# A change to a kernel

A Trainium2 kernel in raw Bass. Each change is traced through the code before it is run; then its result is given, and at the end why.

## The inputs

From the reference program:

~~~python
D_MODEL = 1024
BATCH = 1
SEQ = 512
DEPTH = 1
DEC_BATCH = 1
DEC_SEQ = 64
PAST_LEN = 512
CHUNK = 64
SSM_WIDTH = D_MODEL
SSM_GROUP = 16
SSM_GROUPS = SSM_WIDTH // SSM_GROUP
SSM_STATE = 64
N_HEADS = 16
HEAD_DIM = 64
N_KV_HEADS = 4
Q_PER_KV = N_HEADS // N_KV_HEADS
ATT_WIDTH = N_HEADS * HEAD_DIM
KV_WIDTH = N_KV_HEADS * HEAD_DIM
WINDOW = 128
WIN_CHUNKS = WINDOW // CHUNK
N_MEM = 256
X_HEADS = 4
X_HEAD_DIM = D_MODEL // X_HEADS
X_WIDTH = X_HEADS * X_HEAD_DIM
D_FF = 4 * D_MODEL
EPS = 1e-6
NEG_INF = -1e30
OFF_Q = SSM_WIDTH
OFF_K = OFF_Q + ATT_WIDTH
OFF_V = OFF_K + KV_WIDTH
OFF_GS = OFF_V + KV_WIDTH
OFF_GA = OFF_GS + D_MODEL
IN_WIDTH = OFF_GA + D_MODEL
kernel_name = "hybrid_s5_swa_streaming_step"
~~~

The reference program's inputs, by name, type and shape:

~~~text
x_prompt: float32 [1, 512, 1024]
x_sample: float32 [1, 64, 1024]
mem_prompt: float32 [1, 256, 1024]
cache_win_k: float32 [1, 1, 128, 4, 64]
cache_win_v: float32 [1, 1, 128, 4, 64]
state_ssm_re: float32 [1, 1, 64, 64]
state_ssm_im: float32 [1, 1, 64, 64]
cache_mem_k: float32 [1, 1, 256, 4, 256]
cache_mem_v: float32 [1, 1, 256, 4, 256]
norm_mix_pre: float32 [1, 1024]
norm_mix_post: float32 [1, 1024]
w_in: float32 [1, 1024, 4608]
ssm_a_re: float32 [1, 64, 64]
ssm_a_im: float32 [1, 64, 64]
ssm_log_dt: float32 [1, 64]
ssm_b_re: float32 [1, 64, 64, 16]
ssm_b_im: float32 [1, 64, 64, 16]
ssm_c_re: float32 [1, 64, 16, 64]
ssm_c_im: float32 [1, 64, 16, 64]
ssm_d: float32 [1, 1024]
w_glu: float32 [1, 1024, 1024]
attn_sinks: float32 [1, 16]
p_ssm: float32 [1, 1024, 1024]
p_att: float32 [1, 1024, 1024]
w_out: float32 [1, 1024, 1024]
norm_x_pre: float32 [1, 1024]
norm_x_post: float32 [1, 1024]
norm_mem: float32 [1, 1024]
w_xq: float32 [1, 1024, 1024]
w_xk: float32 [1, 1024, 1024]
w_xv: float32 [1, 1024, 1024]
w_xo: float32 [1, 1024, 1024]
norm_ff_pre: float32 [1, 1024]
norm_ff_post: float32 [1, 1024]
w_ff1: float32 [1, 1024, 4096]
w_ff2: float32 [1, 4096, 1024]
~~~

## The kernel

This version passes the check below. Parts that the changes do not touch are left out, as marked.

~~~python
import math
from contextlib import ExitStack
import concourse.bass as bass
from concourse import mybir
F32 = mybir.dt.float32
F32R = mybir.dt.float32r
I32 = mybir.dt.int32
ACT = mybir.ActivationFunctionType
ALU = mybir.AluOpType
AX = mybir.AxisListType
P = 128
D = 1024
KT = D // P
TP, TS = 512, 64
TT = TP + TS
# ... lines 16 to 18 left out
CH = 64
# ... lines 20 to 22 left out
SB = 4
NB = TT // SB
NBP = TP // SB
PB = 4
# ... lines 27 to 31 left out
T_Z, T_PATT, T_GLU, T_PSSM, T_WOUT = 0, 36, 44, 52, 60
# ... lines 33 to 37 left out
G_MIX_PRE, G_MIX_POST, G_X_PRE, G_X_POST, G_MEM, G_FF_PRE, G_FF_POST, G_D = range(8)
# ... lines 39 to 42 left out
        self.eng, self.sem, self.base, self.k, self.i, self.per = eng, sem, 0, 0, None, 0
# ... lines 44 to 49 left out
        self.k, self.i, self.per, self.first = 0, i, per, first
# ... lines 51 to 54 left out
def build(nc, a):
    ds = bass.ds
    ctx = ExitStack()
    with ctx:
        def at(off, name, shape, dt=F32):
            with ExitStack() as s:
                if off:
                    s.enter_context(nc.sbuf_tensor(f"below_{name}", [P, off // 4], F32))
                return s.enter_context(nc.sbuf_tensor(name, shape, dt))
        X0 = 5120
# ... lines 65 to 68 left out
        S0 = Z0 + 20 * TT * 4
        ident = at(0, "ident", [P, P])
        ones = at(512, "ones", [P, P])
        gains = at(1024, "gains", [P, 64])
# ... lines 73 to 110 left out
        off = [S0]
        def nxt(name, shape, dt=F32):
            n = 4
            for s in shape[1:]:
                n *= s
            r = at(off[0], name, shape, dt)
            off[0] += (n + 31) // 32 * 32
            return r
# ... lines 119 to 130 stand in the diff
        rot = nxt("rot", [P, 4, PB, NB])
        hs = nxt("hs", [P, 2, PB, NB + 1])
        er, ei = ([nxt(f"{n}0", [P, PB, NB])] for n in ("er", "ei"))
# ... lines 134 to 142 stand in the diff
        fb = at(N0 + 4 * TT * 4, "fb", [P, 2, SB, PAIRS])
        npwi = at(N0 + 4 * TT * 4 + 1024, "npwi", [P, 5, PAIRS])
        thl = at(N0 + 4 * TT * 4 + 1664, "thl", [P, 3, PAIRS])
        earg = raw
# ... lines 147 to 156 stand in the diff
        disti = at(N0 + 2 * TT * 4, "disti", [P, 192], I32)
        slope = at(4416, "slope", [P, 8])
        off[0] = S0
        cv = nxt("cv", [P, KV])
        ck = nxt("ck", [P, KV])
        ks = nxt("ks", [P, 2, 192])
        inv = nxt("inv", [P, 4, P])
        kout = nxt("kout", [P, 2, KV])
# ... lines 165 to 215 left out
        p_165 = at(S0 + 50176, "p_165", [P, HT])
        ndump = [at(X0 + 8192, "ndump0", [P, D]), at(X0 + 12288, "ndump1", [P, D])]
        half_s = [[at(X0 + 16384, "h00", [P, 512]), at(S0 + 50176, "h01", [P, 512])],
                  [at(N0, "h10", [P, 512]), at(N0 + 2048, "h11", [P, 512])]]
        dump = at(S0, "dump", [P, 10, 512])
        s1 = at(N0, "s1", [P, 4, 512])
        gp = ctx.enter_context(nc.psum_tensor("gp", [P, 4, 512], F32))
# ... lines 223 to 229 stand in the diff
        def early_slabs(half):
            return q4[:, :, 0:4, half * CH:half * CH + CH]
        def early(tile, half):
            return tile[:, :, 0:4 * CH].rearrange("p (r h) (n q) -> p h r n q", h=2, q=CH)[:, half]
        def late(tile, k):
            return tile[:, k, 4 * CH:].rearrange("p (n q) -> p n q", q=CH)
        Y0, T0 = 2 * NB, 3 * NB
        v_slot = [sp_[:, :, c * NB:(c + 1) * NB] for c in range(2)]
        y_slot = sp_[:, :, Y0:Y0 + NB]
        def by_time(ap):
            return ap.rearrange("p (s c) -> p c s", s=SB)
        def sem(name):
            return ctx.enter_context(nc.semaphore(name))
# ... lines 243 to 263 left out
        evac_act = sem("evac_act")
# ... lines 265 to 268 left out
        const_ready = sem("const_ready")
# ... lines 270 to 277 left out
        g_cp = sem("g_cp")
# ... lines 279 to 282 left out
        coef_ready = sem("coef_ready")
        tab_ready = sem("tab_ready")
        x_tab = sem("x_tab")
# ... lines 286 to 292 stand in the diff
        thl_ready = sem("thl_ready")
        trig_ready = sem("trig_ready")
        e_ready = sem("e_ready")
        v_ps = sem("v_ps")
# ... lines 297 to 308 stand in the diff
        s_read = sem("s_read")
# ... lines 310 to 328 left out
        mml_done = sem("mml_done")
# ... lines 330 to 339 stand in the diff
        xpt_ps = sem("xpt_ps")
# ... lines 341 to 385 left out
        dve_seq = sem("dve_seq")
        pool_seq = sem("pool_seq")
        w_of = {n: a[n][0].rearrange("(k p) c -> p k c", p=P)
# ... lines 389 to 474 left out
        def _(sp):
            def load_w(t, s, src):
                if not isinstance(t, int):
                    sp.wait_ge(wl_done, t - 1)
                elif t >= 2:
                    assert s == raw_slot(t)
                    sp.wait_ge(wl_done, slot_free(t))
                sp.dma_start(wraw[s][:], src).then_inc(w_loaded[s], 16)
# ... lines 483 to 500 left out
            for t in range(2, 10):
                load_w(t, t % 2, w_of["w_in"][:, :, t * P:(t + 1) * P])
# ... lines 503 to 506 left out
                        sp.dma_start(sink[64 * j:64 * j + 64, par::2], src.partition_broadcast(64)).then_inc(sink_loaded, 16)
# ... lines 508 to 516 stand in the diff
                    if t0 in (T_WOUT, T_XK, T_XV, T_XO):
                        c, i, w = j // 4, j % 4, raw_slot(t0 + j)
                        if t0 + j == T_XK + 2:
                            sp.wait_ge(gemm_done, T_XK)
                        else:
                            sp.wait_ge(wl_done, slot_free(t0 + j))
                        sp.dma_start(wraw[w][:].rearrange("p (k a) c -> p k (a c)", k=2),
# ... lines 524 to 529 stand in the diff
                        sp.dma_start(ck[:], a["cache_win_k"][0, 0].rearrange("w h d -> w (h d)")).then_inc(cache_loaded, 16)
                    if t0 == T_PATT and j == 3:
# ... lines 532 to 535 left out
                        sp.dma_start(a["win_v_prompt"][0, 0].rearrange(flat), vp[:, 6, :]).then_inc(state_stored, 16)
# ... lines 537 to 542 stand in the diff
                            for s in range(2):
# ... lines 544 to 548 left out
                    if t0 == T_GLU and j < 7:
# ... lines 550 to 624 left out
        def _(pool):
# ... lines 626 to 631 left out
            seq(g.memset(ident[:], 0.0))
            g.affine_select(out=ident[:], in_=ident[:], compare_op=ALU.not_equal, fill=1.0, base=0,
                            pattern=[[-1, P]], channel_multiplier=1).then_inc(const_ready, 1)
            for j in range(2):
                r = slice(64 * j, 64 * j + 64)
                seq(g.iota(disti[r, :], pattern=[[-1, 192]], base=2 * CH, channel_multiplier=1))
            g.tensor_copy(dist[:], disti[:]).then_inc(dist_ready, 1)
# ... lines 639 to 645 stand in the diff
            def phase_args(m):
                sh = [P, PB, NB]
                th = bk(thl[:, 0, ds(PB * m, PB)], sh)
                tl = bk(thl[:, 1, ds(PB * m, PB)], sh)
                ci = cidx[:].unsqueeze(1).broadcast_to(sh)
# ... lines 651 to 658 left out
            def in_table(m):
                pool.wait_ge(tab_ps, m)
                sh = [P, PB, SB, 16]
                for c, (f0, f1, op) in enumerate(((0, 1, ALU.subtract), (1, 0, ALU.add))):
                    for i, (f, b) in enumerate(((f0, 0), (f1, 1))):
                        fa = fb[:, f, :, ds(PB * m, PB)].rearrange("p s j -> p j s").unsqueeze(3).broadcast_to(sh)
# ... lines 665 to 674 stand in the diff
                zb = zm[m % 3]
                sh = [P, PB, SB + 1, 16]
                sets = (((pw[:, 0], 0), (pw[:, 1], 1), ALU.subtract), ((npwi[:], 0), (pw[:, 0], 1), ALU.subtract))
                for c, (f0, f1, op) in enumerate(sets):
                    for i, (f, b) in enumerate((f0, f1)):
                        fa = f[:, :, ds(PB * m, PB)].rearrange("p s j -> p j s").unsqueeze(3).broadcast_to(sh)
# ... lines 681 to 691 stand in the diff
                if m >= 2:
# ... lines 693 to 702 left out
            pool.wait_ge(coef_ready, 1)
            for m in range(PAIRS // PB):
# ... lines 705 to 713 stand in the diff
                    phase_args(1)
            pool.wait_ge(evac_act, 20)
            pool.wait_ge(h_ready, 7)
            for half in range(2):
                there = slice(64 - 64 * half, 128 - 64 * half)
                g.tensor_copy(kx[64 * half:64 * half + 64], z[there, 16:18, :]).then_inc(kx_ready, 1)
                pool.wait_ge(kx_ready, half + 1)
            pool.wait_ge(gemm_done, T_PATT)
# ... lines 722 to 729 left out
            for n in range(9):
# ... lines 731 to 733 left out
                g.tensor_copy(rdenx[:], rden[:, n % 2, :].unsqueeze(2).broadcast_to([P, 8, HD])).then_inc(rdenx_ready, 1)
# ... lines 735 to 777 left out
        def _(act):
# ... lines 779 to 797 left out
            def halves(ap):
# ... lines 799 to 810 left out
            def row_h(i):
                t0, n = tok[i]
# ... lines 813 to 833 left out
            def evac_z(t, j):
                act.wait_ge(gemm_done, t + 1)
                if 8 <= t < 16:
# ... lines 837 to 839 left out
                    last.then_inc(evac_act, 1)
                elif t < 2:
                    u = z[:, t, :].rearrange("p (s c) -> p c s", s=SB)
                    s_.activation(u[:, 0:64], gp[:, t, 0:256].rearrange("p (c s) -> p c s", s=SB), ACT.Copy)
                    s_.activation(u[:, 64:NB], gp[:, 2 + t, 0:320].rearrange("p (c s) -> p c s", s=SB), ACT.Copy) \
                      .then_inc(evac_act, 1)
                elif t < 8:
                    s_.activation(z[:, t, :].rearrange("p (s h c) -> p h c s", s=SB, h=2),
                                  result(j).rearrange("p h (c s) -> p h c s", s=SB), ACT.Copy).then_inc(evac_act, 1)
                else:
                    s_.activation(halves(z[:, t, :]), result(j), ACT.Copy).then_inc(evac_act, 1)
# ... lines 851 to 876 left out
            for t in range(8):
                split_h(t + AHEAD, t + AHEAD)
                if t == 0:
# ... lines 880 to 883 left out
                    s_.activation(gains[:], sp_[:, 2, 0:64], ACT.Copy).then_inc(g_cp, 1)
# ... lines 885 to 902 left out
                    s_.activation(dz[:, 12], dz[:, 9], ACT.Sin, scale=-0.5, bias=halfpi[:, 0:1]).then_inc(disc_a, 1)
# ... lines 904 to 912 stand in the diff
                    trig(0)
            whole_turns(1)
# ... lines 915 to 936 stand in the diff
                    act.wait_ge(gate_stored[j % 2], 8 * (n - j % 2))
                s_.activation(halves(sq[:, j % 2]), result(j), ACT.Copy).then_inc(evac_act, 1)
                act.wait_ge(evac_act, t + 1)
                act.dma_start(gates[ds(n, 1)].rearrange("o p c -> p (o c)"), sq[:, j % 2]).then_inc(gate_stored[j % 2], 16)
            def z_out(t):
                if t < 20:
                    evac_z(t, t)
                else:
# ... lines 945 to 952 stand in the diff
# ... lines 953 to 960 left out
# ... lines 961 to 966 stand in the diff
# ... lines 967 to 973 left out
# ... lines 974 to 979 stand in the diff
# ... lines 980 to 1022 left out
            with act.Fori(1, 3) as i:
                for b in range(2):
                    band_step(2 * i + b, b)
# ... lines 1026 to 1031 stand in the diff
            early_h(1)
            band_step(7, 1)
            split_h(T_PATT + AHEAD, AHEAD)
# ... lines 1035 to 1044 left out
            for j in range(8):
                if j:
# ... lines 1047 to 1056 stand in the diff
            for j in range(8):
                split_h(T_GLU + j + AHEAD, j + AHEAD)
                act.wait_ge(gemm_done, T_GLU + j + 1)
                s_.activation(halves(raw[:, j % 2]), result(j), ACT.Sigmoid).then_inc(evac_act, 1)
# ... lines 1061 to 1094 left out
            def rows_h(g, u, n):
                act.wait_ge(rows_ps, 5 * g + n)
                t0, rows = row_tokens(u)
# ... lines 1098 to 1126 left out
            def evac_mem(n):
                act.wait_ge(gemm_done, T_XK + 4 * n + 4)
                dst = mk if n < 2 else mv
                for m in range(2):
                    s_.activation(dst[:, m, 512 * (n % 2):512 * (n % 2) + 512], KV_BANK[n][m], ACT.Copy).then_inc(evac_act, 1)
            def key_copy(i):
                act.wait_ge(kvt_ps, i + 1)
                s_.activation(mkT[:, 2 * i:2 * i + 2, :], sp_[:, 2 + i % 2, :].rearrange("p (k c) -> p k c", k=2), ACT.Copy) \
                  .then_inc(kvt_cp, 1)
# ... lines 1136 to 1148 left out
            act.wait_ge(evac_act, ACT_BEFORE[T_XQ])
# ... lines 1150 to 1160 stand in the diff
                if h:
# ... lines 1162 to 1335 left out
        def _(dve):
# ... lines 1337 to 1344 left out
            def halves(ap):
# ... lines 1346 to 1371 left out
            def row_l(i):
                t0, n = tok[i]
# ... lines 1374 to 1392 left out
            v.tensor_copy(st5[:, 2, :].rearrange("r (g p) -> r g p", g=2),
                          dz[0:PAIRS, 31, 0:2].unsqueeze(2).broadcast_to([PAIRS, 2, 64])).then_inc(dt_ready, 1)
            split_l(2, 2)
            def d(i):
                return dz[:, i]
            def tt(out, x0, x1, op):
                seq(v.tensor_tensor(out, x0, x1, op))
            for t in range(8):
# ... lines 1401 to 1442 left out
                if t == 4:
# ... lines 1444 to 1462 left out
                    tt(d(22), pw[:, 1, 4, :], init[:, 1], ALU.mult)
# ... lines 1464 to 1469 stand in the diff
            def b4(ap, m):
                return ap[:, ds(PB * m, PB)].unsqueeze(2)
# ... lines 1472 to 1488 left out
            def scan_and_turn(m):
                b = m % 2
                sh = "p j c -> p (j c)"
                v.tensor_tensor_scan(rot[:, 1].rearrange(sh), rho[b][:].rearrange(sh), rot[:, 0].rearrange(sh), 0.0,
# ... lines 1493 to 1500 stand in the diff
                seq(v.scalar_tensor_tensor(rot[:, 2], rot[:, 3], 2.0, ei[b][:], ALU.mult, ALU.mult))
                v.tensor_tensor(hs[:, 0, :, 1:NB + 1], rot[:, 0], rot[:, 2], ALU.subtract)
                v.scalar_tensor_tensor(rot[:, 1], rot[:, 1], 2.0, ei[b][:], ALU.mult, ALU.mult)
                seq(v.tensor_tensor(rot[:, 3], rot[:, 3], er[b][:], ALU.mult))
                seq(v.tensor_tensor(hs[:, 1, :, 1:NB + 1], rot[:, 1], rot[:, 3], ALU.add))
# ... lines 1506 to 1515 stand in the diff
                scan_and_turn(m)
                split_l(t0 + 1, t0 + 1)
                if m == 7:
                    seq(v.tensor_tensor(bias[:], dist[:].unsqueeze(1).broadcast_to([P, 8, 192]),
                                        slope[:].unsqueeze(2).broadcast_to([P, 8, 192]), ALU.mult))
                split_l(t0 + 2, t0 + 2)
# ... lines 1522 to 1528 left out
            def score(n, b, c0, between=None):
                dve.wait_ge(s_ps, n + 1)
                if n >= 2:
                    dve.wait_ge(pt_ps, 2 * n - 3)
                if c0 == 64:
                    dve.wait_ge(sc_cleared, 1)
                if n:
                    dve.wait_ge(m_ready, n)
                def keys(i, k0, k1, place, least, most):
                    off = (i // 2 % 2) * 192
                    scores = gp[:, 2 * (i % 2) + i // 4, off + k0:off + k1] if n else gp[:, i % 2, 64 * (i // 2):64 * (i // 2) + 64]
                    return v.tensor_tensor_reduce(sc[b][:, i, place:place + k1 - k0], scores,
                                                  bias[:, i, k0:k1], HD ** -0.5, least, ALU.add, ALU.max, most)
                for half in range(2):
                    if half:
                        last.then_inc(s_read, 1)
                    if half and between:
                        between()
                    even, odd = (4 * half, 4 * half + 2), (4 * half + 1, 4 * half + 3)
                    for i in odd:
                        last = keys(i, 128, 192, 0, sink[:, i:i + 1], (mstat if c0 < 128 else mxw)[:, i:i + 1])
                    if c0 < 128:
                        seq(last)
                    for i in even:
                        last = keys(i, c0, 192, c0, sink[:, i:i + 1], mxw[:, i:i + 1])
                    if c0 < 128:
                        for i in odd:
                            last = keys(i, c0, 128, 64 + c0, mstat[:, i:i + 1], mxw[:, i:i + 1])
                last.then_inc(s_read, 1)
                dve.wait_ge(s_read, 2 * n + 2)
                v.tensor_tensor(esink[:, b, :], sink[:], mxw[:], ALU.subtract)
                v.tensor_scalar(negm[:, b, :], mxw[:], -1.0, None, ALU.mult).then_inc(m_ready, 1)
# ... lines 1561 to 1563 left out
            def band_step(n, b):
# ... lines 1565 to 1581 left out
                dve.wait_ge(o_ps, n + 1)
# ... lines 1583 to 1589 stand in the diff
                    split_l(T_PATT + AHEAD, AHEAD)
# ... lines 1591 to 1593 left out
            for j in range(8):
                if j:
                    split_l(T_PATT + j + AHEAD, j + AHEAD)
# ... lines 1597 to 1600 left out
                dve.wait_ge(gemm_done, T_PATT + j + 1)
# ... lines 1602 to 1606 left out
            for j in range(8):
                split_l(T_GLU + j + AHEAD, j + AHEAD)
                dve.wait_ge(evac_act, ACT_BEFORE[T_GLU] + j + 1)
# ... lines 1610 to 1613 left out
            for j in range(8):
# ... lines 1615 to 1617 left out
                v.tensor_tensor(halves(sq[:, j % 2]), result(j), halves(gsig[:, j % 2]), ALU.mult).then_inc(evac_dve, 1)
# ... lines 1619 to 1661 left out
            def rows_l(g, u, n):
                dve.wait_ge(bh_done, 5 * g + n)
                t0, rows = row_tokens(u)
                yH, yL = ((aH, aL), (bH, bL))[g]
                v.tensor_tensor(yL[:, :, t0:t0 + rows].rearrange("p (b k) q -> p b k q", b=2),
                                ROW_BANKS[g][u].rearrange("p b (k q) -> p b k q", k=4)[:, :, :, 0:rows],
                                yH[:, :, t0:t0 + rows].rearrange("p (b k) q -> p b k q", b=2), ALU.subtract).then_inc(bl_done, 1)
# ... lines 1669 to 1720 left out
            def head_norm(h):
                dve.wait_ge(xp_ready, h + 1)
                seq(v.reciprocal(rden[:, h % 2, 0:4], den[:, h % 2, 0:4]))
                v.tensor_tensor(pch[:], pch[:], rden[:, h % 2, 0:4].unsqueeze(2).broadcast_to([P, 4, NMEM]), ALU.mult).then_inc(xn_ready, 1)
            def sample_norm():
                dve.wait_ge(xp_ready, 5)
                seq(v.reciprocal(rden[:, 0, 4:6], den[:, 0, 4:6]))
                v.tensor_tensor(pcs[:], pcs[:], rden[:, 0, 4:6].unsqueeze(2).broadcast_to([P, 2, NMEM]), ALU.mult).then_inc(xn_ready, 1)
# ... lines 1729 to 1734 left out
            for j in range(8):
# ... lines 1736 to 1744 left out
                v.tensor_copy(halves(xq[:, j, :]), result(j)).then_inc(evac_dve, 1)
# ... lines 1746 to 1895 left out
            for q in range(QUARTERS):
# ... lines 1897 to 1918 left out
                for j in range(0 if q else 8):
# ... lines 1920 to 1926 left out
                    else:
                        v.tensor_scalar(halves(raw[:, j % 2]), pair(q, j), 0.0, None, ALU.max).then_inc(evac_dve, 1)
# ... lines 1929 to 1954 left out
        def _(pe):
            mm = nc.tensor.matmul
            tr = nc.tensor.transpose
# ... lines 1958 to 1975 left out
            def first_slabs(h):
                for t in range(2):
# ... lines 1978 to 1998 left out
                    if h and t == 0:
                        pe.wait_ge(vecs_loaded, 128)
                        tr(sp_[:, 2, 0:64], vecs[:], ident[0:64, 0:64]).then_inc(g_ps, 1)
# ... lines 2002 to 2006 left out
            def turn_rows(i):
                t0, n = tok[i]
# ... lines 2009 to 2020 left out
            pe.wait_ge(const_ready, 1)
# ... lines 2022 to 2031 left out
            for t in range(8):
                if t >= 2:
                    z_slab(t, t)
                if t == 1:
                    pe.wait_ge(c_loaded, 32)
                    pe.wait_ge(st_cp, 1)
                    pe.wait_ge(g_cp, 1)
# ... lines 2039 to 2042 left out
                if t == 2:
                    pe.wait_ge(b_loaded, 32)
                    pe.wait_ge(st_cp, 2)
                    for c in range(2):
                        for k in range(16):
                            last = tr(sp_[:, c, k * PAIRS:(k + 1) * PAIRS], braw[:, c, :, k], ident[0:PAIRS, 0:PAIRS])
                    last.then_inc(st_ps, 1)
            def table(m):
# ... lines 2051 to 2053 left out
                else:
# ... lines 2055 to 2098 stand in the diff
                pe.wait_ge(y_evac, m + 1)
                from_states(m, True)
                from_inputs(m, False).then_inc(y_ps, 1)
# ... lines 2102 to 2118 left out
            def first_scores():
                pe.wait_ge(kx_ready, 2)
                keys = k_keys(0, 128)
                pe.wait_ge(evac_act, T_PATT - 1)
# ... lines 2123 to 2141 left out
            def first_turns():
                pe.wait_ge(v_read, 8)
                pe.wait_ge(y_evac, 8)
# ... lines 2145 to 2175 left out
            pe.wait_ge(evac_act, T_PATT)
            band_scores(1, 1, 64, k_keys(1, 64))
            from_states(7, False).then_inc(y_ps, 1)
# ... lines 2179 to 2252 left out
            pe.wait_ge(y_evac, 9)
# ... lines 2254 to 2292 left out
            def turn_row(g, u, n):
# ... lines 2294 to 2296 left out
                if g == 0 and u in ("h", 3):
                    pe.wait_ge(kvt_cp, 2 if u == "h" else 4)
# ... lines 2299 to 2335 left out
            def key_turn(i):
                if i % 2 == 0:
                    pe.wait_ge(evac_act, ACT_BEFORE[T_XK] + i + 2)
# ... lines 2339 to 2346 left out
                last.then_inc(kvt_ps, 1)
            for j in range(16):
                n, i = j // 4, j % 4
                pe.wait_ge(wl_done, T_XK + j + 1)
                if i == 0 and n >= 2:
                    pe.wait_ge(evac_act, ACT_BEFORE[T_XK] + 2 * (n - 1))
# ... lines 2353 to 2369 left out
            def sample_key_turn(i):
# ... lines 2371 to 2382 stand in the diff
                    pe.wait_ge(xp_ready, h)
                for i in range(4):
                    for d in range(2):
                        last = mm(sp_[:, i // 2, (i % 2) * NMEM:(i % 2 + 1) * NMEM], xq[:, 2 * h + d, i * P:(i + 1) * P],
# ... lines 2387 to 2393 stand in the diff
                            k = 2 * (2 * i + par) + d
                            last = mm(gp[64 * par:64 * par + 64, 2, i * NMEM:(i + 1) * NMEM], xq[:, k, TP:TT], smkT[:, k, :],
                                      start=(d == 0), stop=(d == 1), tile_position=(0, 64 * par), skip_group_check=True)
                last.then_inc(xs_ps, 1)
# ... lines 2398 to 2404 stand in the diff
                    pe.wait_ge(ca_l, 1)
                for m in range(2):
                    for i in range(4):
                        last = tr(TURN_BANK[h][:, m, i * P:(i + 1) * P], pch[:, i, m * P:(m + 1) * P], ident[:])
# ... lines 2409 to 2649 left out
~~~

## The check

Each version is built for the chip and then run in the instruction-level simulator with its race detector on. The run must end, and the outputs must be finite and agree with the reference within bounds. A version can fail by a data race, a semaphore race, a deadlock, NaN or inf, wrong values, a read of memory that it has not written, or a refusal by the build. The simulator fills memory that was never written with NaN and refuses most reads of bytes that still belong to an earlier tile.

## Change 1, to the kernel above

~~~diff
--- before.py
+++ after.py
@@ -119,12 +119,16 @@
         btab = nxt("btab", [P, 2, 16, PAIRS])
         ctab = nxt("ctab", [P, 2, PAIRS, 16])
         pw = nxt("pw", [P, 2, 5, PAIRS])
-        xm = nxt("xm", [P, 2, SB, PB, 32])
-        zm = [nxt("zm0", [P, 2, PB, SB + 1, 32])]
+        xd = nxt("xd", [P, 2, 2, 2, SB, 16])
+        xm = nxt("xm", [P, 2, PB, 32])
+        zm = [nxt("zm0", [P, 2, PB, SB + 1, 16])]
         gmix = at(S0 + 4096, "gmix", [P, D])
         dz = at(off[0], "dz", [P, 32, PAIRS])
-        xt = nxt("xt", [P, 2, SB, P])
-        toep = [nxt("toep0", [P, P])]
+        xt = nxt("xt", [P, 2, 2, P])
+        u2 = [nxt("u2_0", [P, PB, NB])]
+        toep = [nxt("toep0", [P, CH])]
+        assert off[0] <= S0 + 23296
+        off[0] = S0 + 23296
         rho = [nxt("rho0", [P, PB, NB])]
         prod = nxt("prod", [P, 2, PB, SB + 1, 16])
         braw = at(off[0], "braw", [PAIRS, 2, P, 16])
@@ -134,9 +138,11 @@
         turns = nxt("turns", [P, PB, NB])
         assert off[0] <= S0 + 52700, off[0] - S0
         off[0] = X0
-        zm.append(nxt("zm1", [P, 2, PB, SB + 1, 32]))
-        zm.append(nxt("zm2", [P, 2, PB, SB + 1, 32]))
-        toep.append(nxt("toep1", [P, P]))
+        zm.append(nxt("zm1", [P, 2, PB, SB + 1, 16]))
+        zm.append(nxt("zm2", [P, 2, PB, SB + 1, 16]))
+        toep.append(nxt("toep1", [P, CH]))
+        ysb = nxt("ysb", [P, PB, NB])
+        off[0] = X0 + 10752
         for n, l in (("rho", rho), ("er", er), ("ei", ei)):
             l.append(nxt(f"{n}1", [P, PB, NB]))
         assert off[0] <= A0
@@ -147,10 +153,9 @@
         sc = [at(A0 + b * 6144, f"sc{b}", [P, 8, 192]) for b in range(2)]
         kx = at(S0 + 42016, "kx", [P, 2, TT])
         ksx = at(S0 + 46624, "ksx", [P, 2, 192])
-        t2 = at(S0 + 48928, "t2", [P, PB, P])
-        u2x = at(S0 + 50976, "u2x", [P, 3, NB])
-        u2y = at(4480, "u2y", [P, NB])
-        u2 = [u2x[:, j, :] for j in range(3)] + [u2y[:]]
+        u2.append(at(S0 + 48928, "u2_1", [P, PB, NB]))
+        t2 = at(S0 + 51232, "t2", [P, PB, CH])
+        dmat = at(4480, "dmat", [P, 8, 16])
         vp = at(S0 + 26624, "vp", [P, 9, KV])
         bias = at(X0 + 10752, "bias", [P, 8, 192])
         dist = at(S0 + 52704, "dist", [P, 192])
@@ -223,7 +228,8 @@
         sp_ = ctx.enter_context(nc.psum_tensor("sp", [P, 4, 512], F32))
         gates = nc.dram_tensor("gates_scratch", (16, P, TT), F32).ap()
         u_away = nc.dram_tensor("u_scratch", (8, P, TT), F32).ap()
-        t_away = nc.dram_tensor("t_scratch", (8, P, P), F32).ap()
+        t_away = nc.dram_tensor("t_scratch", (8, P, CH), F32).ap()
+        y_away = nc.dram_tensor("y_scratch", (8, P, TT), F32).ap()
         x2_away = nc.dram_tensor("x2_scratch", (P, 4, D), F32).ap()
         def late_slab(k):
             return q4[:, k // 2, 4:9, (k % 2) * CH:(k % 2 + 1) * CH]
@@ -286,7 +292,12 @@
         tab_ps = sem("tab_ps")
         xtab_cp = sem("xtab_cp")
         toep_cp = sem("toep_cp")
-        away_stored = sem("away_stored")
+        u_stored = sem("u_stored")
+        t_stored = sem("t_stored")
+        y_stored = sem("y_stored")
+        u_loaded = [sem(f"u_loaded{i}") for i in range(2)]
+        y_loaded = sem("y_loaded")
+        xm_cp = sem("xm_cp")
         turned_loaded = sem("turned_loaded")
         earg_ready = sem("earg_ready")
         turns_ready = sem("turns_ready")
@@ -297,12 +308,9 @@
         h_ready = sem("h_ready")
         y_ps = sem("y_ps")
         y_evac = sem("y_evac")
-        gelu_done = sem("gelu_done")
-        fin_ps = sem("fin_ps")
-        fin_cp = sem("fin_cp")
+        y_mixed = sem("y_mixed")
         va_ps = sem("va_ps")
         va_cp = sem("va_cp")
-        bias_ready = sem("bias_ready")
         dist_ready = sem("dist_ready")
         kx_ready = sem("kx_ready")
         s_ps = sem("s_ps")
@@ -330,10 +338,7 @@
         memr_used = sem("memr_used")
         kvt_ps = sem("kvt_ps")
         kvt_cp = sem("kvt_cp")
-        smk_ps = sem("smk_ps")
-        smk_cp = sem("smk_cp")
         xs_ps = sem("xs_ps")
-        xs_read = sem("xs_read")
         xm_ready = sem("xm_ready")
         xp_ready = sem("xp_ready")
         xn_ready = sem("xn_ready")
@@ -508,9 +513,33 @@
             for n, win in enumerate(("k", "v")):
                 sp.dma_start(a[f"win_{win}_sample"][0, 0, 0:64].rearrange("w h d -> w (h d)"),
                              a[f"cache_win_{win}"][0, 0, 64:128].rearrange("w h d -> w (h d)")).then_inc(stored, 16)
-            with sp.Fori(5, 18) as i:
-                for j in range(2):
-                    load_w(2 * i + j, j, w_of["w_in"][:, :, ds(256 * i + j * P, P)])
+            def inputs_by_time(m):
+                for b in range(2):
+                    for q in range(SB):
+                        r = 64 * b + 16 * q
+                        sp.dma_start(u2[m % 2][r:r + 16], u_away[m, 64 * b:64 * b + 64, q * NB:(q + 1) * NB]
+                                     .rearrange("(w k) c -> k w c", k=16)).then_inc(u_loaded[m % 2], 16)
+            def outputs_by_channel(m):
+                sp.wait_ge(y_stored, 16 * (m + 1))
+                for b in range(2):
+                    for jj in range(2):
+                        for g in range(2):
+                            r = 64 * b + 32 * jj + 16 * g
+                            sp.dma_start(z[r:r + 16, m, :].rearrange("k (s c) -> k s c", s=SB),
+                                         y_away[m, 64 * jj:64 * jj + 64, (2 * b + g) * NB:(2 * b + g + 1) * NB]
+                                         .rearrange("(s k) c -> k s c", k=16)).then_inc(y_loaded, 16)
+            for t in range(10, 36):
+                load_w(t, t % 2, w_of["w_in"][:, :, t * P:(t + 1) * P])
+                if t == 13:
+                    sp.wait_ge(coef_ready, 1)
+                    sp.wait_ge(u_stored, 16 * 8)
+                    inputs_by_time(0)
+                    inputs_by_time(1)
+                if t >= 20 and (t - 17) % 3 == 0:
+                    m = (t - 17) // 3
+                    sp.wait_ge(y_ps, m)
+                    inputs_by_time(m + 1)
+                    outputs_by_channel(m - 1)
             for t0, name in ((T_PATT, "p_att"), (T_GLU, "w_glu"), (T_PSSM, "p_ssm"), (T_WOUT, "w_out"), (T_XK, "w_xk"),
                              (T_XV, "w_xv"), (T_XQ, "w_xq"), (T_XO, "w_xo")):
                 for j in range(8):
@@ -524,6 +553,8 @@
                                      w_of[name][:, 2 * i:2 * i + 2, 512 * c:512 * c + 512]).then_inc(w_loaded[w], 16)
                     else:
                         load_w(t0 + j, j % 2, w_of[name][:, :, j * P:(j + 1) * P])
+                    if t0 == T_PATT and j == 2:
+                        outputs_by_channel(6)
                     if t0 == T_PATT and j == 0:
                         sp.wait_ge(tab_ps, 8)
                         sp.dma_start(cv[:], a["cache_win_v"][0, 0].rearrange("w h d -> w (h d)")).then_inc(cache_loaded, 16)
@@ -537,6 +568,9 @@
                         sp.dma_start(a["win_v_sample"][0, 0, 64:128].rearrange(flat), vp[0:TS, 8, :]).then_inc(state_stored, 16)
                         for i, n in enumerate(("ssm_re_prompt", "ssm_im_prompt", "ssm_re_sample", "ssm_im_sample")):
                             sp.dma_start(a[n][0, 0].rearrange("(r g) p -> r (g p)", g=2), fout[:, i, :]).then_inc(state_stored, 16)
+                        sp.wait_ge(y_evac, 9)
+                        sp.dma_start(y_away[7], ysb[:].rearrange("p w c -> p (w c)")).then_inc(y_stored, 16)
+                        outputs_by_channel(7)
                     if t0 == T_PATT and j >= 3:
                         load_gate = j - 3
                         if load_gate == 0:
@@ -639,7 +673,6 @@
             pool.wait_ge(dist_ready, 1)
             g.memset(xm[:], 0.0)
             g.memset(t2[:], 0.0)
-            g.memset(zm[0][:], 0.0)
             seq(g.memset(fin[:], 0.0))
             def bk(ap, shape):
                 return ap.unsqueeze(len(ap.shape)).broadcast_to(shape)
@@ -665,10 +698,9 @@
                         ba = btab[:, b, :, ds(PB * m, PB)].rearrange("p k j -> p j k").unsqueeze(2).broadcast_to(sh)
                         last = g.tensor_tensor(prod[:, i, :, 0:SB, :], fa, ba, ALU.mult)
                     seq(last)
-                    for h in range(2):
-                        r = slice(64 * h, 64 * h + 64)
-                        seq(g.tensor_tensor(xm[r, c, :, :, 16 * h:16 * h + 16].rearrange("p s j k -> p j s k"), prod[r, 0, :, 0:SB, :],
-                                            prod[r, 1, :, 0:SB, :], op))
+                    halves = [prod[:, i, :, 0:SB, :].rearrange("p (b j) s k -> p b j (s k)", b=2) for i in range(2)]
+                    g.tensor_tensor(xd[:, c].rearrange("p j b s k -> p b j (s k)"), halves[0], halves[1], op).then_inc(x_tab, 1)
+                    pool.wait_ge(x_tab, 2 * m + c + 1)
             def out_table(m):
                 if m >= 3:
                     pool.wait_ge(y_ps, m - 2)
@@ -681,11 +713,9 @@
                         ca = ctab[:, b, ds(PB * m, PB), :].unsqueeze(2).broadcast_to(sh)
                         last = g.tensor_tensor(prod[:, i], fa, ca, ALU.mult)
                     seq(last)
-                    for h in range(2):
-                        r = slice(64 * h, 64 * h + 64)
-                        last = g.tensor_tensor(zb[r, c, :, :, 16 * h:16 * h + 16], prod[r, 0], prod[r, 1], op)
-                        if (c, h) != (1, 1):
-                            seq(last)
+                    last = g.tensor_tensor(zb[:, c], prod[:, 0], prod[:, 1], op)
+                    if c == 0:
+                        seq(last)
                 last.then_inc(tab_ready, 1)
                 pool.wait_ge(tab_ready, m + 1)
             def e_table(m):
@@ -705,9 +735,6 @@
                 in_table(m)
                 if m >= 2:
                     phase_args(m)
-                if m == 1:
-                    g.memset(zm[1][:], 0.0)
-                    seq(g.memset(zm[2][:], 0.0))
                 out_table(m)
                 e_table(m)
                 if m == 0:
@@ -904,9 +931,9 @@
                 if t >= 2:
                     evac_z(t, t)
                     act.wait_ge(evac_act, t + 1)
-                    act.dma_start(u_away[t], z[:, t, :]).then_inc(away_stored, 16)
+                    act.dma_start(u_away[t], z[:, t, :]).then_inc(u_stored, 16)
                 if t in (2, 3):
-                    act.dma_start(u_away[t - 2], z[:, t - 2, :]).then_inc(away_stored, 16)
+                    act.dma_start(u_away[t - 2], z[:, t - 2, :]).then_inc(u_stored, 16)
                 if t == 4:
                     whole_turns(0)
                 if t == 5:
@@ -915,22 +942,35 @@
             def turned_loads(m):
                 if m:
                     act.wait_ge(y_ps, m)
-                act.wait_ge(away_stored, 16 * (8 + m + 1))
-                for s in range(SB):
-                    r = slice(32 * s, 32 * s + 32)
-                    u = u_away[m, :, s * NB:(s + 1) * NB].rearrange("(j r) c -> r j c", r=32)
-                    act.dma_start(u2x[r], u[:, 0:3]).then_inc(turned_loaded, 16)
-                    act.dma_start(u2y[r], u[:, 3]).then_inc(turned_loaded, 16)
-                    act.dma_start(t2[r, :, 32 * s:P], t_away[m, :, 0:P - 32 * s].rearrange("(j r) k -> r j k", r=32)).then_inc(turned_loaded, 16)
+                act.wait_ge(t_stored, 16 * (m + 1))
+                for b in range(2):
+                    for q in range(SB):
+                        r = 64 * b + 16 * q
+                        act.dma_start(t2[r:r + 16, :, 16 * q:CH], t_away[m, 64 * b:64 * b + 64, 0:CH - 16 * q]
+                                      .rearrange("(w k) c -> k w c", k=16)).then_inc(turned_loaded, 16)
+            def xm_copy(m):
+                act.wait_ge(x_tab, 2 * m + 2)
+                for h in range(2):
+                    r = slice(64 * h, 64 * h + 64)
+                    last = s_.activation(xm[r, :, :, 16 * h:16 * h + 16].rearrange("p c w k -> p (c w) k"),
+                                         xd[r, :, :, :, SB - 1, :].rearrange("p c j b k -> p (c j b) k"), ACT.Copy)
+                last.then_inc(xm_cp, 1)
             def xt_copy(m):
                 act.wait_ge(tab_ps, m + 1)
-                s_.activation(xt[:].rearrange("p c (a s) q -> p (c a) (s q)", a=2), sp_[:, :, 0:2 * P], ACT.Copy).then_inc(xtab_cp, 1)
+                s_.activation(xt[:].rearrange("p c j q -> p (c j) q"), sp_[:, :, 0:P], ACT.Copy).then_inc(xtab_cp, 1)
                 if m >= 2:
-                    act.wait_ge(away_stored, 16 * (8 + m))
-                s_.activation(toep[m % 2][:].rearrange("p (b c) -> p b c", b=2), sp_[:, 0:2, T0:T0 + 64], ACT.Copy).then_inc(toep_cp, 1)
+                    act.wait_ge(t_stored, 16 * (m - 1))
+                s_.activation(toep[m % 2][:], sp_[:, 0, T0:T0 + CH], ACT.Copy).then_inc(toep_cp, 1)
             def store_toep(m):
                 act.wait_ge(toep_cp, m + 1)
-                act.dma_start(t_away[m], toep[m % 2][:]).then_inc(away_stored, 16)
+                act.dma_start(t_away[m], toep[m % 2][:]).then_inc(t_stored, 16)
+            def y_copy(m):
+                act.wait_ge(y_ps, m + 1)
+                if m:
+                    act.wait_ge(y_stored, 16 * m)
+                s_.activation(ysb[:], y_slot, ACT.Copy).then_inc(y_evac, 1)
+                act.wait_ge(y_evac, m + 2)
+                act.dma_start(y_away[m], ysb[:].rearrange("p w c -> p (w c)")).then_inc(y_stored, 16)
             def evac_gate(t, j, n):
                 act.wait_ge(gemm_done, t + 1)
                 if not isinstance(n, int) or n >= 2:
@@ -945,8 +985,11 @@
                     evac_gate(t, t, t - 20)
             def ssm_step(m):
                 for i, t in enumerate(SSM_SLABS[m]):
+                    if i == 1 and m:
+                        y_copy(m - 1)
                     split_h(t + AHEAD, t + AHEAD)
                     if i == 1:
+                        xm_copy(m + 1)
                         if m < 6:
                             products(m + 2)
                         xt_copy(m + 1)
@@ -961,6 +1004,8 @@
             for t in range(8, 12):
                 split_h(t + AHEAD, t + AHEAD)
                 z_out(t)
+                if t == 8:
+                    xm_copy(0)
                 if t == 9:
                     xt_copy(0)
                     store_toep(0)
@@ -974,6 +1019,7 @@
             a35, b35, c35 = SSM_SLABS[7]
             split_h(a35 + AHEAD, a35 + AHEAD)
             z_out(a35)
+            y_copy(6)
             turned_loads(7)
             split_h(b35 + AHEAD, b35 + AHEAD)
             act.wait_ge(va_ps, 1)
@@ -1026,6 +1072,7 @@
             def early_h(half):
                 act.wait_ge(att_done, 4)
                 act.wait_ge(y_ps, 8)
+                act.wait_ge(y_stored, 16 * 8)
                 s_.activation(early(eH, half), early_slabs(half), ACT.Copy).then_inc(eh_ready, 1)
             early_h(0)
             band_step(6, 0)
@@ -1047,10 +1094,10 @@
                     split_h(T_PATT + j + AHEAD, j + AHEAD)
                 if j == 0:
                     gate_sig(0)
-                    act.wait_ge(y_evac, 9)
-                    for k in range(KT):
-                        s_.activation(z[:, k, :], z[:, k, :], ACT.Gelu_apprx_tanh).then_inc(gelu_done, 1)
-                    act.wait_ge(gelu_done, 8)
+                    act.wait_ge(y_loaded, 16 * 64)
+                    for k in range(KT - 1):
+                        s_.activation(z[:, k, :], z[:, k, :], ACT.Gelu_apprx_tanh)
+                    seq(s_.activation(z[:, KT - 1, :], z[:, KT - 1, :], ACT.Gelu_apprx_tanh))
                 s_.activation(bH[:, j, :].rearrange("p (c s) -> p c s", s=SB), by_time(z[:, j, :]), ACT.Copy).then_inc(in_h, 1)
                 if j:
                     gate_sig(j)
@@ -1150,11 +1197,11 @@
             act.dma_start(a["mem_k_prompt"][0, 0].rearrange("(m p) h d -> p m (h d)", p=P), mk[:]).then_inc(mem_stored, 16)
             act.dma_start(a["mem_v_prompt"][0, 0].rearrange("(m p) h d -> p m (h d)", p=P), mv[:]).then_inc(mem_stored, 16)
             def sample_key_copy(i):
-                act.wait_ge(smk_ps, i + 1)
+                act.wait_ge(kvt_ps, 4 + i + 1)
                 s_.activation(smkT[:, 2 * i:2 * i + 2, :],
-                              sp_[:, 2 + i % 2, :].rearrange("p (k c) -> p k c", k=2), ACT.Copy).then_inc(smk_cp, 1)
+                              sp_[:, 2 + i % 2, :].rearrange("p (k c) -> p k c", k=2), ACT.Copy).then_inc(kvt_cp, 1)
             def value_h(m):
-                act.wait_ge(smk_ps, 4)
+                act.wait_ge(kvt_ps, 8)
                 s_.activation(mvH[:, m, :], mv[:, m, :], ACT.Copy).then_inc(mvh_ready, 1)
             def head_exp(h):
                 act.wait_ge(xm_ready, h + 1)
@@ -1464,6 +1511,11 @@
                     tt(a4init[:, 0], d(21), d(22), ALU.subtract)
                     tt(d(21), pw[:, 0, 4, :], init[:, 1], ALU.mult)
                     tt(d(22), pw[:, 1, 4, :], init[:, 0], ALU.mult)
+                    dve.wait_ge(const_ready, 1)
+                    dve.wait_ge(g_cp, 1)
+                    seq(v.reduce_sum(d(26)[:, 0:16], ident[:].rearrange("p (w k) -> p k w", k=16), axis=AX.X))
+                    seq(v.tensor_tensor(dmat[:], gains[:, 8 * G_D:8 * G_D + 8].unsqueeze(2).broadcast_to([P, 8, 16]),
+                                        d(26)[:, 0:16].unsqueeze(1).broadcast_to([P, 8, 16]), ALU.mult))
                     v.tensor_tensor(a4init[:, 1], d(21), d(22), ALU.add).then_inc(coef_ready, 1)
                     dve.wait_ge(st_ps, 3)
                     v.memset(hs[:, :, :, 0:1], 0.0).then_inc(y_evac, 1)
@@ -1493,8 +1545,6 @@
                                      ALU.mult, ALU.add)
                 seq(v.tensor_tensor_scan(rot[:, 3].rearrange(sh), rho[b][:].rearrange(sh), rot[:, 2].rearrange(sh), 0.0,
                                          ALU.mult, ALU.add))
-                if m:
-                    y_out(m - 1)
                 t0 = SSM_SLABS[m][0] + AHEAD
                 split_l(t0, t0)
                 v.tensor_tensor(rot[:, 0], rot[:, 1], er[b][:], ALU.mult)
@@ -1506,10 +1556,10 @@
                 v.tensor_copy(fin[:, :, PB * m:PB * m + PB, 0:1], hs[:, :, :, NBP:NBP + 1])
                 seq(v.tensor_copy(fin[:, :, PB * m:PB * m + PB, 1:2], hs[:, :, :, NB:NB + 1]))
                 v.tensor_copy(hs[:, :, :, NBP:NBP + 1], init[:, :, PB * m:PB * m + PB].unsqueeze(3)).then_inc(h_ready, 1)
-            def y_out(m):
-                dve.wait_ge(y_ps, m + 1)
-                u = z[:, m, :].rearrange("p (s c) -> p s c", s=SB)
-                v.scalar_tensor_tensor(u, u, gains[:, 8 * G_D + m:8 * G_D + m + 1], y_slot, ALU.mult, ALU.add).then_inc(y_evac, 1)
+            def last_y():
+                dve.wait_ge(y_ps, 8)
+                dve.wait_ge(y_stored, 16 * 7)
+                v.tensor_copy(ysb[:], y_slot).then_inc(y_evac, 1)
             def ssm_step(m):
                 t0 = SSM_SLABS[m][0] + AHEAD
                 turn_in(m)
@@ -1583,7 +1633,7 @@
                 v.tensor_tensor(q4[:, :, ds(n, 1), :].rearrange("p r o c -> p r (o c)"),
                                 sp_[:, 2, :].rearrange("p (r c) -> p r c", r=4), inv[:], ALU.mult).then_inc(att_done, 1)
             score(0, 0, 128)
-            score(1, 1, 64, lambda: y_out(7))
+            score(1, 1, 64, last_y)
             for n in range(9):
                 band_step(n, n % 2)
                 if n == 7:
@@ -2055,44 +2105,67 @@
                     pe.wait_ge(v_read, m)
                     pe.wait_ge(toep_cp, m)
                     pe.wait_ge(y_evac, m)
+                pe.wait_ge(xm_cp, m + 1)
                 for c in range(2):
-                    for q in range(SB):
-                        i = SB * c + q
-                        tr(sp_[:, i // 2, (i % 2) * P:(i % 2 + 1) * P], xm[:, c, q].rearrange("p j k -> p (j k)"), ident[:])
-                for h in range(2):
-                    for c in range(2):
-                        for j in range(PB):
-                            last = mm(sp_[32 * j:32 * j + 32, h, T0:T0 + 64], xm[:, c, SB - 1, j, :],
-                                      zm[m % 3][:, c, j, 2 * h:2 * h + 2, :].rearrange("p s k -> p (s k)"),
-                                      start=(c == 0), stop=(c == 1), tile_position=(0, 32 * j))
+                    for jj in range(2):
+                        tr(sp_[:, 2 * c + jj, 0:P], xd[:, c, jj].rearrange("p b s k -> p (b s k)"), ident[:])
+                for j in range(PB):
+                    r = slice(32 * j, 32 * j + 32)
+                    mm(sp_[r, 0, T0:T0 + CH], xm[:, 0, 2 * (j % 2) + j // 2, :], zm[m % 3][:, 0, j, 0:SB, :].rearrange("p s k -> p (s k)"),
+                       start=True, stop=False, tile_position=(0, 32 * j))
+                for j in range(PB):
+                    r = slice(32 * j, 32 * j + 32)
+                    mm(sp_[r, 0, T0:T0 + 16], ident[:, r], dmat[:, m, :], start=False, stop=False, tile_position=(0, 32 * j))
+                for j in range(PB):
+                    r = slice(32 * j, 32 * j + 32)
+                    last = mm(sp_[r, 0, T0:T0 + CH], xm[:, 1, 2 * (j % 2) + j // 2, :], zm[m % 3][:, 1, j, 0:SB, :].rearrange("p s k -> p (s k)"),
+                              start=False, stop=True, tile_position=(0, 32 * j))
                 last.then_inc(tab_ps, 1)
             def inputs(m):
                 pe.wait_ge(xtab_cp, m + 1)
                 pe.wait_ge(toep_cp, m + 1)
-                pe.wait_ge(evac_act, 8)
+                pe.wait_ge(u_loaded[m % 2], 16 * 8 * (m // 2 + 1))
                 for c in range(2):
-                    for q in range(SB):
-                        for j in range(PB):
-                            r = slice(32 * j, 32 * j + 32)
-                            last = mm(sp_[:, j, c * NB:(c + 1) * NB], xt[r, c, q, :], z[r, m, q * NB:(q + 1) * NB],
-                                      start=(q == 0), stop=(q == SB - 1), tile_position=(32 * j, 0))
+                    for jj in range(2):
+                        for b in range(2):
+                            for g in range(2):
+                                r, o = slice(64 * b, 64 * b + 64), slice(64 * g, 64 * g + 64)
+                                last = mm(sp_[o, 2 * b + jj, c * NB:(c + 1) * NB], xt[r, c, jj, o], u2[m % 2][r, 2 * jj + g, :],
+                                          start=True, stop=True, tile_position=(64 * b, 64 * g))
                 last.then_inc(v_ps, 1)
-            def y(q, j):
-                return sp_[32 * j:32 * j + 32, q, Y0:Y0 + NB]
+            MIXED, SAME = ((1, 0), (0, 1)), ((0, 0), (1, 1))
+            def states_of(m, first, regions):
+                for c in range(2):
+                    for b, g in regions:
+                        for jj in range(2):
+                            r, o = slice(64 * g, 64 * g + 64), slice(64 * jj, 64 * jj + 64)
+                            last = mm(sp_[o, 2 * b + g, Y0:Y0 + NB],
+                                      zm[m % 3][r, c, 2 * b + jj, 1:SB + 1, :].rearrange("p s k -> p (s k)"),
+                                      hs[r, c, 2 * b + jj, 0:NB], start=(c == 0 and first), stop=(c == 1 and not first),
+                                      tile_position=(64 * g, 64 * jj))
+                return last
+            def inputs_of(m, first, regions):
+                for b, g in regions:
+                    for jj in range(2):
+                        r, o = slice(64 * b, 64 * b + 64), slice(64 * jj, 64 * jj + 64)
+                        last = mm(sp_[o, 2 * b + g, Y0:Y0 + NB], t2[r, 2 * jj + g, :], u2[m % 2][r, 2 * jj + g, :],
+                                  start=first, stop=not first, tile_position=(64 * b, 64 * jj))
+                return last
             def from_states(m, first):
-                for q in range(SB):
-                    for c in range(2):
-                        for j in range(PB):
-                            last = mm(y(q, j), zm[m % 3][:, c, j, q + 1, :], hs[:, c, j, 0:NB], start=(c == 0 and first),
-                                      stop=(c == 1 and not first), tile_position=(0, 32 * j))
-                return last
+                if first:
+                    states_of(m, True, MIXED).then_inc(y_mixed, 1)
+                    return states_of(m, True, SAME)
+                states_of(m, False, SAME)
+                pe.wait_ge(y_mixed, m + 1)
+                return states_of(m, False, MIXED)
             def from_inputs(m, first):
-                pe.wait_ge(turned_loaded, 16 * 12 * (m + 1))
-                for q in range(SB):
-                    for j in range(PB):
-                        last = mm(y(q, j), t2[:, j, 32 * q:32 * q + 32], u2[j], start=first, stop=not first,
-                                  tile_position=(0, 32 * j))
-                return last
+                pe.wait_ge(turned_loaded, 16 * 8 * (m + 1))
+                if first:
+                    inputs_of(m, True, MIXED).then_inc(y_mixed, 1)
+                    return inputs_of(m, True, SAME)
+                inputs_of(m, False, SAME)
+                pe.wait_ge(y_mixed, m + 1)
+                return inputs_of(m, False, MIXED)
             def outputs(m):
                 pe.wait_ge(h_ready, m + 1)
                 pe.wait_ge(v_read, m + 2)
@@ -2371,12 +2444,12 @@
                 if i == 0:
                     pe.wait_ge(smk_loaded, 16)
                 if i >= 2:
-                    pe.wait_ge(smk_cp, i - 1)
+                    pe.wait_ge(kvt_cp, 4 + i - 1)
                 for k in range(2):
                     for m in range(2):
                         c = (2 * i + k) * P
                         last = tr(sp_[:, 2 + i % 2, (2 * k + m) * P:(2 * k + m + 1) * P], smk[:, m, c:c + P], ident[:])
-                last.then_inc(smk_ps, 1)
+                last.then_inc(kvt_ps, 1)
             def head_scores(h):
                 pe.wait_ge(evac_dve, DVE_BEFORE[T_XQ] + 2 * h + 2)
                 if h:
@@ -2387,7 +2460,7 @@
                                   mkT[:, 2 * h + d, :], start=(d == 0), stop=(d == 1))
                 last.then_inc(xs_ps, 1)
             def sample_scores():
-                pe.wait_ge(smk_cp, 4)
+                pe.wait_ge(kvt_cp, 8)
                 for i in range(2):
                     for d in range(2):
                         for par in range(2):
@@ -2398,7 +2471,7 @@
             def head_turn(h):
                 pe.wait_ge(xn_ready, h + 1)
                 if h == 0:
-                    pe.wait_ge(smk_cp, 4)
+                    pe.wait_ge(kvt_cp, 8)
                 elif h < 3:
                     pe.wait_ge(xpt_l, h)
                 else:
~~~

### Trace

1. Hunks in order.
- SBUF: new `xd`, `dmat`, `ysb`, `u2[0..1]`; `xm`, `zm`, `xt`, `toep`, `t2` shrink; two offsets pinned.
- DRAM: `t_away` gets CH columns; new `y_away`.
- Semaphores: `away_stored` splits into `u_stored`, `t_stored`; new `y_stored`, `u_loaded[0..1]`, `y_loaded`, `xm_cp`, `y_mixed`; seven removed.
- SP: loop unrolled; `inputs_by_time`, `outputs_by_channel`; store of `y_away[7]`.
- Pool: `zm` memsets go; `in_table` writes `xd`, increments `x_tab`; `out_table` writes whole `zb[:, c]`.
- ACT: `turned_loads`, `xm_copy`, `xt_copy`, `y_copy`; `early_h` waits `y_stored`; Gelu waits `y_loaded`; sample keys use `kvt_*`.
- DVE: `dmat` built; `y_out` replaced by `last_y`.
- PE: `table` changed; `inputs`, `from_states`, `from_inputs` retiled in 64×64 tiles over `sp_`; `kvt_*` counts.

2. Space. From S0, in bytes: btab 4096, ctab 4096, pw 1280 (PAIRS = 32, eight trips of PB), xd 2048, xm 1024, zm0 2560, xt 2048, u2_0 4·144·4 = 2304, toep0 256. Sum 19712, under 23296. The old sum: 9472 + 4096 + 5120 + 4096 + 512 = 23296, so `rho0` stays put. At X0: 2560 + 2560 + 256 + 2304 = 7680, under 10752. `u2_1` ends at 51232, `t2` at 52256, below `dist` at 52704. `dmat` spans 4480 to 4992, under X0. Semaphores: eight added, eight removed counting `away_stored`.

3. `dz` starts at S0 + 15104, 4096 bytes long, and overlays `xt` and the head of `u2_0` (17152 on). Does the first load of `u2[0]` hit live `dz`? SP waits `coef_ready` 1. That increment sits on the last DVE op printed that reads d(21), d(22), after the `d(26)` reduction and the `seq` on `dmat`. Whether DVE uses `dz` after t == 4 is left out. On the printed lines, closed.

4. `x_tab`. It was declared before; the printed old `in_table` did not increment it. Now it rises twice per trip: Pool waits 1, 2 at m = 0, and 15, 16 at m = 7, and `xm_copy(m)` waits 2m + 2. Each increment is followed by Pool's own wait, so each value has one meaning. Lines 651 to 658, 693 to 702 and 2051 to 2053 are left out; an old increment there would disturb these counts, and none is printed.

5. `xd` and `xm` reuse. `in_table(m)` waits `tab_ps` m: `table(m-1)` has finished, and it waited `xm_cp` m, so both readers of `xd` are done. `xm_copy(m+1)` overwrites `xm`; it waits `x_tab` 2m + 4, which follows `tab_ps` m + 1. Off-diagonal blocks come from the kept `g.memset(xm[:], 0.0)`. `zm` has no padding left, so the dropped memsets leave nothing unwritten.

6. `u_stored`. Eight stores, SP waits 128: the full total. `u_loaded`: `inputs(m)` waits 128·(m//2 + 1). Loads of m + 1 are issued after `y_ps` m, and `outputs(m-1)` waited `v_read` m + 1, so the previous batch on that semaphore was consumed first. t = 20 gives m = 1, t = 35 gives m = 6: loads 2..7, outputs 0..5; 6 and 7 follow later. `y_loaded` totals 8·8·16 = 1024 = 16·64. Slot reuse of `u2[(m+1)%2]` is closed by `y_ps` m, since matmuls complete in order.

7. `t_stored`. `turned_loads(m)` waits 16(m + 1). Old code held one store in flight with `away_stored` 16·(8 + m) before copy m. The new wait is `16 * (m - 1)`, for m ≥ 2: enough for slot reuse of `toep[m % 2]`, which store m − 2 read. Can stores m and m + 1 be in flight together? The Trainium skill, page DMA: Bandwidth & Descriptors, states that two DMAs sharing a semaphore can meet a count with mixed increments. `store_toep(0)` is at t = 9. `xt_copy(1)` in `ssm_step(0)` has no wait on `t_stored`, nor had it before. Where `turned_loads(m)` is called relative to `store_toep(m+1)` is left out, except `turned_loads(7)`, which needs the total 128. If `turned_loads(m)` precedes `store_toep(m+1)` on ACT, one store is in flight; if it follows, 16(m + 1) is ambiguous, where for m ≥ 1 the old wait in `xt_copy(m+1)` had already settled it. This stays open.

8. `y_stored`. `y_copy(m)` waits 16m before its store, so one store is in flight. SP's store 7 follows `y_evac` 9, which `last_y` raises after `y_stored` 112. SP waits 16(m + 1): could store m + 1 already be running? It is issued only after ACT (for store 7, DVE) saw 16(m + 1), so that value is first reached by store m alone. `y_evac`: memset 1, `y_copy(m)` gives m + 2, `last_y` 9; `outputs(m)` waits m + 1.

9. Deadlock on SP at t = 20: waits `y_ps` 1, then `y_stored` 16, before load 21. `y_copy(0)` stands at i == 1 of `ssm_step(1)`, before its `split_h`. With three slabs per step and (33, 34, 35) or similar for step 7, step 1 covers about 15 to 17, so prior splits need loads up to 15 + AHEAD, under 21 for small AHEAD. `SSM_SLABS` and `AHEAD` are left out; the printed `split_l(2, 2)` suggests 3. No cycle follows.

10. Writes into `z[:, m]` by DMA. Earlier readers: the `u_away` stores, closed by `u_stored` 128 on SP; PE no longer reads `z[r, m]`, so dropping `evac_act` 8 is harmless.

11. PSUM in `table`. The transposes write columns 0:128 of banks 0..3. In bank 0 four column-tile groups use disjoint quadrants; start, then `dmat` on 16 columns, then stop. The Trainium skill, page PSUM — Partial Sum Buffer, says the first matmul clears bits per bank and quadrant and any matmul write sets them, so both later matmuls add. Partition 32j + r takes `dmat` row 32j + r, the D term on the diagonal lag 0 block.

12. Row tiles per bank. That page warns that different row tiles must not write one bank together. `inputs`: bank 2b + jj, row tile 64b, one row tile per bank. In y, bank 2b + g takes row tile 64g from states and 64b from inputs. SAME banks agree; MIXED banks (1, 2) change row tile, and the second phase waits `y_mixed` m + 1, raised once per m. Between `inputs` and `outputs`, `v_read` m + 2 orders; `table` waits `v_read` and `y_evac`. For m = 7 the order is inverted with `band_scores(1, 1, 64, k_keys(1, 64))` between on `gp`; `first_turns` waits `y_evac` 8 and its banks are left out.

13. Layout. Pair j = 2b + jj; transposed `xd[:, c, jj]` has partitions (b, s, k). `u2` row 64b + 16q + k, w = 2jj + g, matches channel 64b + 16w + k. The v bank 2b + jj equals j. `xm` index 2(j%2) + j//2 matches the order (jj, b). `y_away` rows (jj, s, k), columns (b, g) return to channel 64b + 32jj + 16g. The factor order of `fb` over s is unchanged.

14. `kvt`: four prompt increments, then values 5..8; PE waits 4 + i − 1 for slot i%2. `ysb` at X0 + 5376 against later users of X0: `early_h` now waits `y_stored` 128; other users are left out.

15. Weighing. No printed line yields a certain fault. The open points are the shared `t_stored` count of step 7 and overlays on `ysb` and `u2` from unprinted code. The riskiest new access is the MIXED-bank accumulation, closed by `pe.wait_ge(y_mixed, m + 1)`. The forecast is a pass, with a semaphore or data race the likeliest alternative.

Verdict before the run: it passes the check (chance of passing: 57 in 100).

### Result

The version failed with a data race.

~~~text
RaceCondition: Single-core race (core 0)
WRITE(hs) without proper synchronization with prior op READ(hs) which is PE instruction #959, but this WRITE is only synchronized with PE instructions through #910.
Prior Instruction I-6300 :  PE Matmult wait:S[y_evac]>=1 out=[dt.float32@sp_set+1312:[[2048, 64], [1, 144]]] in=[dt.float32@hs_set+290:[[1160, 64], [1, 144]], dt.float32@zm0_set+176:[[640, 64], [1, 64]]] start_tensor_calc=True stop_tensor_calc=False tile_size=(64, 64) tile_position=(0, 0) 
Current Instruction I-3512 : DVE TensorTensor wait:S[dve_seq]>=101 out=[dt.float32@hs_set+1:[[1160, 128], [145, 4], [1, 144]]] in=[dt.float32@rot_set:[[2304, 128], [1, 576]], dt.float32@rot_set+1152:[[2304, 128], [1, 576]]] op=AluOpType.subtract 
~~~

## Trying a fix

The prior read is a matmul of `states_of(0, True, MIXED)`: `zm0`, `y_evac` 1, and `hs` offset 290 = 2·145, pair 2. The later write is the subtract into `hs[:, 0, :, 1:NB + 1]` in `scan_and_turn(1)`. `dve_seq` 101 is a wait on DVE's own counter, so it orders nothing against PE; DVE knows PE through #910 only, and the read is #959. The change deleted `if m:` / `y_out(m - 1)` from `scan_and_turn`. That call's `dve.wait_ge(y_ps, m)` also guarded the single `hs` buffer. `y_copy` now waits on ACT, which holds back no DVE write. The repair must make DVE wait for `y_ps` m before the first `hs` write, which also covers the later ones. The final copy keeps its wait in `last_y`.

~~~diff
--- before.py
+++ after.py
@@ -1546,4 +1546,6 @@
                 seq(v.tensor_tensor_scan(rot[:, 3].rearrange(sh), rho[b][:].rearrange(sh), rot[:, 2].rearrange(sh), 0.0,
                                          ALU.mult, ALU.add))
+                if m:
+                    dve.wait_ge(y_ps, m)
                 t0 = SSM_SLABS[m][0] + AHEAD
                 split_l(t0, t0)
~~~

`y_ps` m follows every matmul of `outputs(m - 1)`, since matmuls complete in order, so all reads of `hs` for trip m − 1 end before trip m writes it. The wait stands where the old `y_out` had it, after `turn_in(m)`, so `v_read` m + 1 can still arrive. New inputs come from SP and ACT, and no printed cycle runs through this wait. Hidden faults remain possible in `t_stored`, `ysb` overlays and later stages, so a pass is likely but not sure. Chance of passing: 70 in 100.

The patched version passed the check.

The run confirms the patch: it cures the race, and no second fault showed; it was not run on a chip. It also holds `split_l(t0, t0)` and the `rot` products behind the matmuls; by the printed lines the wait could also stand just before the first `hs` write (not run). "holds back no DVE write" is too broad: `last_y` writes `ysb` only after `y_stored` 112, which the stores in `y_copy` raise. The raced write into `hs` was not held back. That `v_read` "can still arrive" rests on left-out lines: where `v_read` rises is not printed.

## Why change 1 failed

The deciding rule is in the Trainium skill, page Trainium Architecture — The Big Picture: engines run in parallel and synchronize only through semaphores. Before the change, the first line of `y_out(m - 1)` protected `hs` as a side effect of evacuating PSUM on VectorE.

On a chip PE could read the next trip's states, depending on timing (not run).

The trace in hindsight. Step 1 recorded "`y_out` replaced by `last_y`", which on VectorE holds for `y_out(7)` alone, and no later step listed the waits that left with the removed lines `if m: y_out(m - 1)`. Step 8 followed the evacuation of the PSUM slot to ScalarE's `y_copy`, and step 10 followed the writes of `z` to the DMAs that SP issues. No step visited `hs`.

The printed code was enough to find it: the `hs` writes stand a few lines below the deleted call, and `hs` has no slot index. Step 6 used `y_ps` to close the reuse of `u2` and did not ask the same for `hs`, which matmuls before that increment also read. Step 15's "No printed line yields a certain fault" therefore overlooked the fault.

The byte sums of step 2 and the counts of steps 4, 6 and 8 recount correctly. The `t_stored` waits left open in step 7 stand unchanged in the patched version. The race detector accepted them, but the left-out order of the calls is still not shown. Step 7's "enough for slot reuse" rests on that order too: if store m − 1 may run beside store m − 2, its increments can help to fill `16 * (m - 1)`.

To carry over. When a step moves from one engine to another, list every wait that leaves the first engine with it. For each later access on that engine, check whether that wait was what ordered it after another engine's conflicting access to the same bytes.
